# A change to a kernel

A Trainium2 kernel in raw Bass. Each change is traced through the code before it is run; then its result is given, and at the end why.

## The inputs

From the reference program:

~~~python
D_MODEL = 1024
BATCH = 1
SEQ = 256
DEPTH = 2
GRID_W = 64
CTX_LEN = 256
NORM_EPS = 1e-6
RW_HEAD_DIM = 64
RW_DIM = D_MODEL // 2
RW_HEADS = RW_DIM // RW_HEAD_DIM
RW_LORA_W = 32
RW_LORA_A = 32
RW_LORA_G = 96
RW_GN_EPS = 64e-5
RW_COLS = 3 * RW_DIM + 2 * RW_LORA_W + 2 * RW_LORA_A + RW_LORA_G
RW_SPLITS = (RW_DIM, 2 * RW_DIM, 3 * RW_DIM, 3 * RW_DIM + 2 * RW_LORA_W, 3 * RW_DIM + 2 * RW_LORA_W + 2 * RW_LORA_A)
MB_HEAD_DIM = 64
MB_DIM = D_MODEL // 2
MB_HEADS = MB_DIM // MB_HEAD_DIM
MB_GROUPS = 2
MB_STATE = 128
MB_CONV = 5
MB_CHUNK = 128
MB_XBC = MB_DIM + 2 * MB_GROUPS * MB_STATE
MB_COLS = MB_DIM + MB_XBC + 2 * MB_HEADS
MB_SPLITS = (MB_DIM, MB_DIM + MB_XBC)
MIX_IN = RW_COLS + MB_COLS
MIX_OUT = RW_DIM + MB_DIM
NA_HEAD_DIM = 64
NA_HEADS = D_MODEL // NA_HEAD_DIM
NA_KH = 8
NA_KW = 16
NA_QB = 16
NA_KB = 32
D_FF = 2816
N_EXPERTS = 8
TOP_K = 2
CHUNK = 64
D_CONV = D_MODEL // 4
CONV_WIDTH = 31
SB_HEAD_DIM = 64
D_SB = D_MODEL // 2
RET_HEAD_DIM = 64
def setup_inputs(seed=0):
    out = dict(first_inputs(seed))
    for name, value in second_inputs(seed + 1).items():
        if name != "x":
            out[name + "_2"] = value
    return out
def setup_inputs(seed=0):
    import zlib
    import numpy as np
    out = dict(_drawn_inputs(seed))
    spreads = {}
    factors = {'rw_w_up': 3.576,
     'rw_gn_w': 3.758,
     'rw_gn_b': 3.299,
     'mb_conv_b': 3.106,
     'mb_d': 3.45,
     'na_rpb': 5.68,
     'moe_router_b': 3.271,
     'ffn1_norm_2': 4.341,
     'conv_b_2': 3.772,
     'conv_ln_g_2': 33.862,
     'conv_ln_b_2': 35.234,
     'ret_norm_g_2': 38.741,
     'ffn2_norm_2': 5.532,
     'final_norm_2': 8.339}
    for name, (base, spread) in spreads.items():
        noise = np.random.default_rng([zlib.crc32(name.encode()), seed]).standard_normal(out[name].shape)
        drawn = base * np.exp(spread * noise) if base else spread * noise
        out[name] = jnp.asarray(drawn.astype(out[name].dtype))
    for name, factor in factors.items():
        out[name] = (out[name] * factor).astype(out[name].dtype)
    return out
~~~

## The kernel

This version passes the check below. Parts that the changes do not touch are left out, as marked.

~~~python
from contextlib import ExitStack
import numpy as np
import concourse.bass as bass
from concourse import mybir
F32 = mybir.dt.float32
F32R = mybir.dt.float32r
ACT = mybir.ActivationFunctionType
ALU = mybir.AluOpType
AX = mybir.AxisListType
P = 128
D = 1024
KT = D // P
SEG = 256
CTX, LAT = 0, 1
T2 = 2 * SEG
DFF = 2816
FT = DFF // P
NE = 8
RING = 3
LEAD = 2
EPS = 1e-6
E05 = float(np.exp(np.float32(-0.5)))
RC = 64
NRC = SEG // RC
RLEV = 5
MC = 128
NMC = T2 // MC
CONV2 = 31
GS = 32
NX = 15
SLOTS = (NE + NX) * GS
NQ = 6
FSTEP = 256
NSTEP = DFF // FSTEP
SETS1 = NSTEP * KT
SETS = SETS1 + 2 * FT
SET_RING = 3
X_ACT = ((0,), (4, 5), (8, 9), (12,))
X_DVE = ((1, 2, 3), (6, 7), (10, 11), (13, 14))
BIG = 1e30
PARAMS = [("b_ada", 96), ("n_mix", 16), ("n_ffn", 16), ("n_fin", 8), ("mu_p", 14), ("mu_n", 14),
          ("w0", 8), ("a0", 8), ("kk", 4), ("ka", 4), ("rk", 8), ("gnw", 4), ("gnb", 4),
          ("cw", 40), ("cb", 8), ("mbd", 4), ("mbn", 4), ("dtb", 1), ("alog", 1),
          ("n1", 16), ("nm", 16), ("n2", 16), ("c2w", 124), ("c2b", 4), ("c2g", 4), ("c2bb", 4),
          ("rtg", 4), ("nf2", 8), ("eps", 1), ("rb", 8), ("rw", 64), ("sel", 2)]
COL = {}
_c = 0
for _n, _w in PARAMS:
    COL[_n] = (_c, _c + _w)
    _c += _w
NPAR = _c
CONSTS = [("ident", 128), ("ones", 128), ("bones", 128), ("i64", 64),
          ("mx", 256), ("lv", 2 * (RLEV + 1) * 2 * 64), ("scan64", 1024),
          ("scan128", 512), ("mssd", 256)]
CCOL = {}
_c = 0
for _n, _w in CONSTS:
    CCOL[_n] = (_c, _c + _w)
    _c += _w
NCON = _c
CONSTS_B = [("iota", 16), ("tri", 128), ("smask", 128), ("rot", 128), ("cos", 256), ("sin", 256),
            ("dret", 4 * 384)]
BCOL = {}
_c = 0
for _n, _w in CONSTS_B:
    BCOL[_n] = (_c, _c + _w)
    _c += _w
NCONB = _c
STREAM = [("w_in", 27), ("w_out", 8), ("ffn_ctx", 3 * FT), ("ffn_lat", 3 * FT), ("qkv", 24),
          ("na_out", 8)]
for _l in range(2):
    STREAM += [(f"f1_{_l}", 3 * FT), (f"in_{_l}", 24), (f"out_{_l}", 8), (f"f2_{_l}", 3 * FT)]
ADA_EARLY = 16
ADA_LATE = 80
ADA_RING = 8
BASE = {}
_c = 0
for _n, _w in STREAM:
    BASE[_n] = _c
    _c += _w
NTILES = _c + LEAD
SECOND = {"tok_ps": ("mod_ps", 1), "moe_rank": ("tot_ps", 1), "gat_ps": ("mb_ss", 1), "h_silu": ("tm_ps", 1),
          "sp_ps": ("xtm_ps", 1), "x_acc": ("btm_ps", 1), "tok_hi": ("cv", 1), "x_act": ("dt_l", 1),
          "y_hi": ("aneg", 1), "sp_sb": ("dt_u", 1), "moe_a": ("dt_rows", 1), "moe_mask": ("dt_abs", 1),
          "tok_lo": ("dt_w", 1), "x_dve": ("mb_sq", 2), "onehot": ("mb_ms", 1), "y_out": ("mb_done", 1),
          "routing": ("lora", 32), "lg_ps": ("etot", 1), "r_dif": ("dec_rows", 1), "r_exp": ("row_ps", 2),
          "extra_id": ("row_sb", 2), "gates": ("xdd", 6), "gt_act": ("y_pe", 8), "gt_dve": ("y_sb", 4),
          "x_out": ("st_ps", 6), "slot_ps": ("g_ps", 8), "slot_sb": ("mb_rt", 1), "moe_free": ("mb_r", 1), "x_scaled": ("e1", 16),
          "r_ready": ("e2", 16), "r_ps": ("dd", 16)}
def build(nc, io):
    with ExitStack() as es:
        cursor = [nc.sbuf_base + (-nc.sbuf_base) % 64]
        def sb(name, shape, dt=F32, at=None):
            size = int(np.prod(shape[1:])) * 4
            off = cursor[0] if at is None else at
            if at is None:
                cursor[0] += (size + 31) // 32 * 32
            assert off + size <= nc.sbuf_usable_end, (name, off + size)
            return nc.alloc_sbuf_tensor_at(name, list(shape), dt, offset=off)
        ring0 = cursor[0]
        raw = sb("w_raw", [P, RING, 1024])
        whi = sb("w_hi", [P, RING, 1024], F32R)
        wlo = sb("w_lo", [P, RING, 1024], F32R)
        hT = sb("hT", [P, KT, T2])
        g_at = cursor[0]
        g_hi = sb("g_hi", [P, 2, SEG], F32R)
        g_lo = sb("g_lo", [P, 2, SEG], F32R)
        g_f = sb("g_f", [P, 2, SEG])
        sil = sb("sil", [P, 2, SEG])
        rs = sb("rs", [P, T2])
        mod = sb("mod", [P, 96, 2])
        gsm = sb("gsm", [P, 4, KT, 2])
        par = sb("par", [P, NPAR])
        ident = sb("ident", [P, 128])
        ones = sb("ones", [P, 128])
        bones = sb("bones", [P, 128])
        area = cursor[0]
        a_hi = sb("a_hi", [P, KT, T2], F32R)
        a_lo = sb("a_lo", [P, KT, T2], F32R)
        arena = cursor[0]
        END = nc.sbuf_usable_end // 64 * 64
        def lay(start, items):
            out = []
            for name, shape in items:
                out.append(sb(name, shape, at=start))
                start += (int(np.prod(shape[1:])) * 4 + 31) // 32 * 32
            return out + [start]
        zrw, con, zx, zg, zdt, m0 = lay(arena, [
            ("zrw", [P, 14, 2, 260]), ("con", [P, NCON - 384]), ("zx", [P, 8, 2, 260]),
            ("zg", [P, 4, T2]), ("zdt", [P, T2])])
        zx_at = m0 - (4 * T2 + T2 + 8 * 520) * 4
        ps = es.enter_context(nc.psum_tensor("ps", [P, 8, 512], F32))
        def pc(name, i=0, n=None):
            a, b = COL[name]
            return par[:, a + i:(a + i + n) if n else b]
        def cc(name):
            a, b = CCOL[name]
            return con[:, a - 384:b - 384]
        class Signal:
            def __init__(self, name):
                first, self.start = SECOND.get(name, (None, 0))
                self.sem = S(first).sem if first else es.enter_context(nc.semaphore(name))
                self.taken = {}
                self.one = (self.sem, 1)
                self.dma = (self.sem, 16)
            def next(self, who, n=1):
                self.taken[who] = self.taken.get(who, self.start) + n
                return self.sem, self.taken[who]
        names = {}
        def S(name):
            if name not in names:
                names[name] = Signal(name)
            return names[name]
        ada_raw = sb("ada_raw", [P, ADA_EARLY, 1024], at=zx_at)
        ada_late = sb("ada_late", [P, ADA_RING, 1024], at=ring0 + 4096)
        deep_loaded = [S(f"deep_loaded{i}") for i in range(6)]
        raw_loaded = [S(f"raw_loaded{i}") for i in range(RING)]
        hi_ready, lo_ready, tile_used = S("hi_ready"), S("lo_ready"), S("tile_used")
        act_evac, dve_evac = S("act_evac"), S("dve_evac")
        block = es.enter_context(nc.Block())
        def repeat(eng, n, unroll, body, first=0):
            full = (n - first) // unroll
            if full >= 2:
                with eng.Fori(0, full) as i:
                    for j in range(unroll):
                        body(i * unroll + (first + j), j)
            else:
                full = 0
            for t in range(first + full * unroll, n):
                body(t, (t - first) % unroll)
        def one(t):
# ... lines 172 to 202 left out
        def head_order(tiles, order=tuple(range(KT))):
# ... lines 204 to 213 left out
        def run_tiles(eng, who, base, count, after=None, t0=0, ahead=0, short=0):
# ... lines 215 to 460 left out
        def dve_ffn_late(dve, link, base, F):
            g0 = gcount["dve"]
            gcount["dve"] += F
            def hidden(f, th3, tout, par_):
                dve.wait_ge(tile_used.sem, used(base, th3))
                nc.vector.tensor_tensor(xr[:, par_, :, :], ps[:, 4 + 2 * par_:6 + 2 * par_, 0:SEG],
                                        bc(rs[:, 0:SEG].unsqueeze(1), [P, 2, SEG]), ALU.mult
# ... lines 468 to 574 left out
        def bc(ap, shape):
            return ap.broadcast_to(list(shape))
# ... lines 577 to 603 left out
        def dve_norm(dve, link, seg, work, gain, shift, final=None, full=None, early=None):
# ... lines 605 to 652 left out
        def dve_norm2(dve, link, gain, shift, early, between=None):
# ... lines 654 to 709 left out
        def pe_cols(row, bank, col):
            for c in range(KT):
                last = nc.tensor.matmul(ps[:, bank, col + 2 * c:col + 2 * c + 2], row[:, c * P:(c + 1) * P], pc("sel"),
# ... lines 713 to 741 left out
        def modulation(eng, link, j0, n, src):
            link(eng.tensor_tensor(mod[:, j0:j0 + n, :], src, bc(pc("b_ada", j0, n).unsqueeze(2), [P, n, 2]), ALU.add))
        def norm_gain(eng, link, L, h):
# ... lines 745 to 748 left out
            link(eng.tensor_tensor(dst, dst, bc(g.unsqueeze(2), [P, KT, 2]), ALU.mult))
# ... lines 750 to 796 left out
        def dve_resid(dve, link, base, count, segs, coef, splits=8, ahead=0):
# ... lines 798 to 824 left out
        def dve_ffn_out(dve, link, base, F, seg, coef, normed=True):
# ... lines 826 to 833 left out
        wm, cm_, wm_b, cm_b, hin, _ = lay(area, [
            ("wm", [P, 2, 512]), ("cm_", [P, 2, 512]), ("wm_b", [P, 2, 512]), ("cm_b", [P, 2, 512]),
# ... lines 836 to 844 left out
        wms, cms = (wm, wm_b), (cm_, cm_b)
# ... lines 846 to 938 left out
        def dve_dt_scan(dve, link):
            link(nc.vector.tensor_scalar(dt_u, dt_z, pc("alog", 0, 1)[0:DT], -1.0, ALU.mult, ALU.mult))
            link(nc.vector.tensor_tensor_scan(dt_w, cc("scan128")[0:DT], dt_u, 0.0, ALU.mult, ALU.add))
            tot = dt_ch(dt_w)[:, :, MC - 1:MC]
            link(nc.vector.tensor_tensor(dt_ch(dt_l), bc(tot, [DT, NMC, MC]), dt_ch(dt_w), ALU.subtract))
        def dve_dt_back(dve, link):
            b = dt_b
            link(nc.vector.tensor_tensor(du[b], dw[b], du[b], ALU.subtract))
            link(nc.vector.tensor_tensor(dt_ch(dw[b]), bc(dt_ch(dw[b])[:, :, MC - 1:MC], [8, NMC, MC]),
                                         dt_ch(du[b]), ALU.subtract))
            link(nc.vector.tensor_copy(dl_[b], du[b]))
        def dve_dt_rows(dve, link):
            b = dt_b
            dg = e1[0:DT, 0:NMC * DT].rearrange("p (c j) -> p c j", c=NMC)
            link(nc.vector.tensor_copy(dg, bc(ident[0:DT, 0:DT].unsqueeze(1), [DT, NMC, DT])))
            f = slice(0, 32)
            link(nc.vector.tensor_tensor(dg[f], dg[f], bc(dt_ch(dw[f])[:, :, MC - 1:MC], [32, NMC, DT]), ALU.mult))
            nc.vector.tensor_tensor(dg[b], dg[b], bc(dt_ch(dw[b])[:, :, 0:1], [8, NMC, DT]), ALU.mult
# ... lines 957 to 1026 left out
        def dve_states(dve, link):
# ... lines 1028 to 1030 left out
            def weighted(i):
# ... lines 1032 to 1034 left out
                nc.vector.tensor_tensor(heads8(xdt[:, i % 2, :]), heads8(xtm[:, c, :]),
                                        bc(tw[:, c, 32 * d:32 * d + 8].unsqueeze(2), [P, 8, 64]), ALU.mult
                                        ).then_inc(*S("xdd").one)
            def add_state(i):
# ... lines 1039 to 1044 left out
                link(nc.vector.tensor_tensor(dst, heads8(hin[:, d, c, :]),
                                             bc(et[:, c, 32 * d:32 * d + 8].unsqueeze(2), [P, 8, 64]), ALU.mult))
# ... lines 1047 to 1075 left out
        def dve_ssd(dve, link):
            y_pe = S("y_pe").sem
            for n, (c, g) in enumerate(STEPS):
                cs = slice(c * MC, (c + 1) * MC)
                gb, db = (1, 2) if n % 2 == 0 else (5, 6)
                dve.wait_ge(*S("g_ps").next("dve"))
                link(nc.vector.tensor_tensor(gm[:], bc(ps[:, gb, 0:P].unsqueeze(1), [P, 2, P]),
                                             cc("mssd").rearrange("p (d t) -> p d t", d=2), ALU.mult))
                if n >= 2:
                    dve.wait_ge(y_pe, n - 1)
                for d in range(2):
                    dve.wait_ge(*S("e1").next("dve"))
                    h0 = 32 * d + 4 * g
                    link(nc.vector.tensor_tensor(h4(cms[n % 2][:, d, :]), h4(e1s[d][:]),
                                                 bc(xct(6 + g)[:, cs].unsqueeze(1), [P, 4, MC]), ALU.mult))
                    link(nc.vector.tensor_tensor(h4(dds[d][:]), h4(ps[:, db + d, :]),
                                                 bc(tmv[:, 1, c, h0:h0 + 4].unsqueeze(2), [P, 4, MC]), ALU.subtract))
                    nc.vector.tensor_scalar(dds[d][:], dds[d][:], 0.0, None, ALU.min).then_inc(*S("dd").one)
                if g == 0:
                    if c:
                        dve.wait_ge(y_pe, n)
                    for d in range(2):
                        link(nc.vector.tensor_tensor(heads8(xdt[:, d, :]), heads8(xtm[:, c, :]),
                                                     bc(tmv[:, 0, c, 32 * d:32 * d + 8].unsqueeze(2), [P, 8, 64]),
                                                     ALU.mult))
                for d in range(2):
                    dve.wait_ge(*S("e2").next("dve"))
                    nc.vector.tensor_tensor(h4(wms[n % 2][:, d, :]), h4(e1s[d][:]),
                                            bc(gm[:, d, :].unsqueeze(1), [P, 4, MC]), ALU.mult
                                            ).then_inc(*S("wm").one)
                dve.wait_ge(*S("wm").next("dve", 2))
            dve.wait_ge(y_pe, len(STEPS))
        def act_ssd(act):
# ... lines 1109 to 1113 left out
            for n, (c, g) in enumerate(STEPS):
                db = 2 if n % 2 == 0 else 6
                for d in range(2):
                    act.wait_ge(*S("bc_ps").next("act"))
                    if n:
                        act.wait_ge(*S("wm").next("act"))
# ... lines 1120 to 1126 left out
            act.wait_ge(*S("wm").next("act", 2))
        def pe_ssd(pe):
            def prepare(n):
                c, g = STEPS[n]
                cs = slice(c * MC, (c + 1) * MC)
                gb, db = (1, 2) if n % 2 == 0 else (5, 6)
                nc.tensor.matmul(ps[:, gb, 0:P], xct(4 + g)[:, cs], xct(6 + g)[:, cs], start=True, stop=True
                                 ).then_inc(*S("g_ps").one)
                for d in range(2):
                    for h in range(4):
                        j = 32 * d + 4 * g + h
                        last = nc.tensor.matmul(ps[:, db + d, h * MC:(h + 1) * MC],
                                                ident[0:DT, j:j + 1].broadcast_to([DT, P]), dw[0:DT, cs],
                                                start=True, stop=True)
                    last.then_inc(*S("bc_ps").one)
            prepare(0)
            for n, (c, g) in enumerate(STEPS):
                if n + 1 < len(STEPS):
                    prepare(n + 1)
                pe.wait_ge(*S("wm").next("pe", 2))
# ... lines 1147 to 1220 left out
        ar, bt, kt, _ = lay(area, [("ar", [P, 2, 4, NRC, 2, RC]), ("bt", [P, 2, 4, SEG]), ("kt", [P, 2, 4, SEG])])
        bon, st, dls, t0_ = lay(zx_at, [
            ("bon", [P, 4, SEG]), ("st", [P, 2, 4, RC]), ("dls", [P, 2, 4, NRC])])
# ... lines 1224 to 1228 left out
        br, kr, tt, xs, nl, btt, ktt, vtt, rh, uu, _r = lay(t0_, [
            ("br", [P, 2, 4, P]), ("kr", [P, 2, 4, P]), ("tt", [P, 2, 2, 4, RC]),
            ("xs", [P, 2, 4, RC]), ("nl", [P, 2, 2, 4, RC]), ("btt", [P, 2, 4, RC]),
            ("ktt", [P, 2, 4, RC]), ("vtt", [P, 2, 4, RC]), ("rh", [P, 2, 4, RC]), ("uu", [P, 2, 4, RC])])
# ... lines 1233 to 1248 left out
        def dve_keys(dve, link, seg):
            kk4 = bc(pc("kk").unsqueeze(2), [P, 4, SEG])
# ... lines 1251 to 1271 left out
        def dve_rwprep(dve, link, seg):
            last = seg - 1
            zr, zk = (zseg(slice(4 * q, 4 * q + 4), seg) for q in range(2))
            if seg == CTX:
                link(nc.vector.memset(st[:], 0.0))
# ... lines 1277 to 1282 left out
            flc = lambda a: a.rearrange("p m (c l) -> p (m c) l", l=RC)
            for d in range(2):
                ld, cu = ldd[d], cud[d]
                dve.wait_ge(*S("wa_sig").next("dve"))
                link(nc.vector.tensor_tensor_scan(fl(cu[:]), cc("scan64"), fl(ld[:]), 0.0, ALU.mult, ALU.add))
                tot = dls[:, d, :, :].rearrange("p m c -> p (m c)")
                link(nc.vector.tensor_copy(tot, flc(cu[:])[:, :, RC - 1:RC].rearrange("p a o -> p (a o)")))
                if d == 0:
                    link(nc.vector.tensor_tensor(fl(ld[:]), fl(cu[:]), fl(ld[:]), ALU.subtract))
                else:
                    link(nc.vector.tensor_tensor(flc(cu[:]), bc(tot.unsqueeze(2), [P, 16, RC]), flc(cu[:]), ALU.subtract))
# ... lines 1294 to 1306 left out
            c4 = lambda a: a.rearrange("p m (c l) -> p m c l", l=RC)
            for d in range(2):
# ... lines 1309 to 1311 left out
                for m in range(4):
                    link(nc.vector.scalar_tensor_tensor(
                        ar[:, d, m, :, 0, :], c4(kn[:])[:, m], -1.0, c4(exc[:])[:, m], ALU.mult, ALU.mult))
                    link(nc.vector.tensor_tensor(ar[:, d, m, :, 1, :], c4(zr)[:, m], c4(ee[:])[:, m], ALU.mult))
                link(nc.vector.tensor_tensor(ee[:], kn[:], ic[:], ALU.mult))
                link(nc.vector.tensor_tensor(bt[:, d, :, :], ee[:], inc[:], ALU.mult))
# ... lines 1318 to 1322 left out
        def dve_bonus(dve, link, seg, n):
            if n < 2:
                rk = bc(pc("rk", 4 * n, 4).unsqueeze(2), [P, 4, SEG])
# ... lines 1326 to 1345 left out
        def act_lora_sig(act, d):
            act.wait_ge(*S("wa_ps").next("act"))
            for m in range(4):
                cs = slice((m % 2) * SEG, (m % 2 + 1) * SEG)
                nc.scalar.activation(ldd[d][:, m, :], ps[:, 4 + m // 2, cs], ACT.Sigmoid, bias=pc("w0", 4 * d + m, 1))
                last = nc.scalar.activation(icd[d][:, m, :], ps[:, 6 + m // 2, cs], ACT.Sigmoid,
# ... lines 1352 to 1358 left out
                act_lora_sig(act, 1)
                act_key_root(act, 2)
                act_rwout_root(act, CTX)
            g0 = (3, 6)[seg]
            for d in range(2):
                act.wait_ge(*S("rw_dec").next("act"))
                inc, exc = (cud[0], ldd[0]) if d == 0 else (ldd[1], cud[1])
                nc.scalar.activation(eed[d][:], inc[:], ACT.Exp, scale=-E05)
                nc.scalar.activation(exc[:], exc[:], ACT.Exp, scale=-E05)
                nc.scalar.activation(dls[:, d, :, :], dls[:, d, :, :], ACT.Exp, scale=-E05).then_inc(*S("rw_e").one)
                act.wait_ge(*S("rw_e").next("act"))
                nc.scalar.activation(inc[:], inc[:], ACT.Exp, scale=E05).then_inc(*S("rw_exp").one)
                if d == 0:
                    if seg == CTX:
                        act_late_cols(act, 2)
                    act_late_rows(act, g0)
            for g in range(g0, (4, 9)[seg]):
                act_late_cols(act, g)
                act_late_rows(act, g + 1)
            if seg == CTX:
                act_late_cols(act, 4)
                act_lora_in(act, LAT)
        def pe_lora_up(seg, d):
            for m in range(4):
                cs = slice((m % 2) * SEG, (m % 2 + 1) * SEG)
                for q in range(2):
                    rows = slice(64 * q + 32 * d, 64 * q + 32 * d + 32)
                    last = nc.tensor.matmul(ps[:, 4 + 2 * q + m // 2, cs], lora[rows, m * P:(m + 1) * P],
                                            zseg(12, seg, rows), start=True, stop=True)
            last.then_inc(*S("wa_ps").one)
        def pe_rwprep(pe, seg):
            if seg == LAT:
                pe_late_rows(pe, 5, 6)
                pe.wait_ge(*S("st_done").next("pe", 2))
                pe_bonus_sum(pe)
                pe_rwout_sum(pe, "ln_in", y_back(CTX), "ln_mu")
                pe.wait_ge(*S("lw_act").next("pe", 2))
                pe_late_free(pe, 5)
                pe_lora_up(seg, 0)
                pe.wait_ge(*S("bon_in").next("pe"))
                pe.wait_ge(*S("kk_sq").next("pe"))
                pe_head_sums(bs, 2).then_inc(*S("kk_ps").one)
                pe_late_cols(pe, 5, 3)
            pe.wait_ge(*S("wa_sig").next("pe"))
            pe_lora_up(seg, 1)
            if seg == LAT:
                pe_rwout_var(pe, CTX)
            else:
                pe.wait_ge(*S("kk_r").next("pe"))
                pe_head_spread(bs[:, 0, :], 2).then_inc(*S("kk_sp").one)
                pe_late_cols(pe, 2, 0)
                pe.wait_ge(S("late_mod").sem, 3)
                pe_late_rows(pe, 3, 0)
            pe.wait_ge(*S("wa_sig").next("pe"))
            if seg == LAT:
                pe_late_rows(pe, 6, 6)
                pe.wait_ge(S("late_mod").sem, 6)
                pe.wait_ge(*S("kk_r").next("pe"))
                pe_head_spread(bs[:, 0, :], 2).then_inc(*S("kk_sp").one)
                pe_rwout_spread(pe, CTX)
                pe.wait_ge(*S("kn_done").next("pe"))
                pe_rwout_gate(pe, CTX)
            for g in range((3, 6)[seg], (4, 9)[seg]):
                pe_late_cols(pe, g, 4)
                pe_late_rows(pe, g + 1, 6)
            if seg == CTX:
                pe_late_cols(pe, 4, 4)
                pe.wait_ge(S("late_mod").sem, 5)
            else:
                pe_late_free(pe, 9)
        def hp(e):
            return slice(64 * e, 64 * e + 64)
        def pairs(fn):
            for d in range(2):
                for m in range(4):
                    for e in range(2):
                        last = fn(d, m, e)
            return last
        def heads_of(d, fn):
            for m in range(4):
# ... lines 1439 to 1444 stand in the diff
            ch = (n, NRC - 1 - n)
            cs = [slice(c * RC, (c + 1) * RC) for c in ch]
            if n == 0:
                pe.wait_ge(*S("rw_prep").next("pe"))
            for d in range(2):
                if n > 0:
                    pe.wait_ge(*S("st_done").next("pe"))
                both = lambda d, m, e: ar[hp(e), d, m, ch[d], :, :].rearrange("p q l -> p (q l)")
                heads_of(d, lambda d, m, e: nc.tensor.matmul(
                    ps[hp(e), d, m * P:(m + 1) * P], bt[hp(e), d, m, cs[d]], both(d, m, e), start=True, stop=True))
                heads_of(d, lambda d, m, e: nc.tensor.matmul(
# ... lines 1456 to 1461 stand in the diff
                                                       ident[hp(e), hp(e)], start=True, stop=True)
                      ).then_inc(*S("bkv_ps").one)
            pe.wait_ge(*S("tm_sb").next("pe"))
            pairs(lambda d, m, e: nc.tensor.matmul(ps[hp(e), 6, col(m, d)], zseg(8 + m, seg, hp(e))[:, cs[d]],
                                                   ident[hp(e), hp(e)], start=True, stop=True)
                  ).then_inc(*S("bkv_ps").one)
# ... lines 1468 to 1498 stand in the diff
                nc.tensor.matmul(o, st[hp(e), d, m, :], ar[hp(e), d, m, ch[d], 1, :], start=True, stop=False)
                nc.tensor.matmul(o, uu[hp(e), d, m, :], br[hp(e), d, m, RC:2 * RC], start=False, stop=False)
                return nc.tensor.matmul(o, vtt[hp(e), d, m, :], kr[hp(e), d, m, RC:2 * RC], start=False, stop=True)
            def ss(d, m, e):
                o = ps[hp(e), 2 + d, col(m)]
                nc.tensor.matmul(o, btt[hp(e), d, m, :], uu[hp(e), d, m, :], start=True, stop=False)
                return nc.tensor.matmul(o, ktt[hp(e), d, m, :], vtt[hp(e), d, m, :], start=False, stop=True)
            for d in range(2):
                pe.wait_ge(*S("u_sb").next("pe"))
                heads_of(d, yy).then_inc(*S("yr_ps").one)
                heads_of(d, ss).then_inc(*S("s_ps").one)
        def bank(i, half=0, n=4):
            return ps[:, i, half * 256:half * 256 + n * RC].rearrange("p (m l) -> p m l", l=RC)
        def act_solve(act, n):
            for dst, b_ in ((btt, 6), (ktt, 7), (vtt, 6)):
                act.wait_ge(*S("bkv_ps").next("act"))
                nc.scalar.activation(dst[:].rearrange("p d m l -> p (d m l)"), ps[:, b_, :], ACT.Copy
                                     ).then_inc(*S("tm_sb").one)
            for lv in range(RLEV):
                for d in range(2):
                    act.wait_ge(*S("x_ps").next("act"))
                    nc.scalar.activation(xs[:, d, :, :], bank(d), ACT.Copy).then_inc(*S("x_sb").one)
            for d in range(2):
                act.wait_ge(*S("rh_ps").next("act"))
                nc.scalar.activation(rh[:, d, :, :], bank(4 + d), ACT.Copy).then_inc(*S("rh_sb").one)
            for d in range(2):
                act.wait_ge(*S("u_ps").next("act"))
                nc.scalar.activation(uu[:, d, :, :], bank(6 + d), ACT.Copy).then_inc(*S("u_sb").one)
        def dve_solve(dve, link, seg, n):
# ... lines 1528 to 1534 stand in the diff
            dve_bonus(dve, link, seg, n)
            for d in range(2):
# ... lines 1537 to 1548 stand in the diff
                dve.sem_inc(S("lv_in").sem, 1)
            for lv in range(RLEV):
                if lv < RLEV - 1:
                    for d in range(2):
                        link(mask_n(lv + 1, d))
                for d in range(2):
                    dve.wait_ge(*S("t_ps").next("dve"))
                    if lv < RLEV - 1:
                        t2_ = tt[:, d, :, :, :].rearrange("p s m l -> p (s m) l")
                        link(nc.vector.tensor_tensor(t2_, t2_, bank(2 + d, 0, 8), ALU.add))
                        dve.sem_inc(S("lv_in").sem, 1)
                    else:
                        nc.vector.tensor_tensor(tt[:, d, 1, :, :], tt[:, d, 1, :, :], bank(2 + d, 1), ALU.add
                                                ).then_inc(*S("tT_done").one)
            for d in range(2):
                dve.wait_ge(*S("yr_ps").next("dve"))
                c = ch[d]
                if d == 0:
                    dst = o0[:, 0:4, seg * SEG + c * RC:seg * SEG + (c + 1) * RC]
                else:
                    dst = y_back(seg)[:, :, c * RC:(c + 1) * RC]
                link(nc.vector.tensor_copy(dst, bank(d)))
                dve.wait_ge(*S("s_ps").next("dve"))
                link(nc.vector.tensor_tensor(st[:, d, :, :], st[:, d, :, :], bank(2 + d), ALU.add))
                link(nc.vector.tensor_tensor(st[:, d, :, :], st[:, d, :, :],
                                             bc(dls[:, d, :, ch[d]:ch[d] + 1], [P, 4, RC]), ALU.mult))
                dve.sem_inc(S("st_done").sem, 1)
        def dve_rwout_sum(dve, link, seg):
            link(nc.vector.tensor_tensor(y_back(seg), y_back(seg), o0[:, 0:4, seg_cols(seg)], ALU.add))
            dve.sem_inc(S("ln_in").sem, 1)
        def dve_rwout_centre(dve, link, seg):
            yb = y_back(seg)
            dve.wait_ge(*S("ln_mu").next("dve"))
            for b_ in range(2):
                link(nc.vector.scalar_tensor_tensor(halves(yb, b_), bank2(b_), -1.0 / 64, halves(yb, b_), ALU.mult, ALU.add))
            link(nc.vector.tensor_tensor(y_sq(seg), yb, yb, ALU.mult))
            dve.sem_inc(S("ln_sq").sem, 1)
        def dve_rwout_var(dve, link, seg):
            dve.wait_ge(*S("ln_var").next("dve"))
            link(nc.vector.tensor_scalar(y_sq(seg)[:, 0, :], ps[:, 0, 0:SEG], 1.0 / 64, 64e-5, ALU.mult, ALU.add))
            dve.sem_inc(S("ln_ve").sem, 1)
        def dve_rwout_inverse(dve, link, seg):
            dve.wait_ge(*S("ln_rt").next("dve"))
            link(nc.vector.reciprocal(y_sq(seg)[:, 0, :], y_sq(seg)[:, 0, :]))
            dve.sem_inc(S("ln_r").sem, 1)
        def dve_rwout_end(dve, link, seg):
            y, yb = o0[:, 0:4, seg_cols(seg)], y_back(seg)
            dve.wait_ge(*S("ln_sp").next("dve"))
            for b_ in range(2):
                link(nc.vector.tensor_tensor(halves(yb, b_), halves(yb, b_), bank2(b_), ALU.mult))
            for m in range(4):
                link(nc.vector.tensor_scalar(yb[:, m, :], yb[:, m, :], pc("gnw", m, 1), pc("gnb", m, 1),
                                             ALU.mult, ALU.add))
            link(nc.vector.tensor_tensor(yb, yb, bon[:], ALU.add))
            dve.wait_ge(*S("gate_ps").next("dve"))
            for b_ in range(2):
                link(nc.vector.tensor_tensor(halves(y, b_), halves(yb, b_), bank2(2 + b_), ALU.mult))
        def pe_rwout_sum(pe, ready, src, out):
            pe.wait_ge(*S(ready).next("pe"))
            for b_ in range(2):
                last = nc.tensor.matmul(bank2(b_), bones[:], halves(src, b_), start=True, stop=True)
            last.then_inc(*S(out).one)
        def pe_rwout_var(pe, seg):
            pe.wait_ge(*S("ln_sq").next("pe"))
            pe_head_sums(y_sq(seg), 0).then_inc(*S("ln_var").one)
        def pe_rwout_spread(pe, seg):
            pe.wait_ge(*S("ln_r").next("pe"))
            pe_head_spread(y_sq(seg)[:, 0, :], 0).then_inc(*S("ln_sp").one)
        def pe_rwout_gate(pe, seg):
            for m in range(4):
                last = nc.tensor.matmul(ps[:, 2 + m // 2, (m % 2) * SEG:(m % 2 + 1) * SEG], gup[:, m * P:(m + 1) * P],
                                        zseg(13, seg), start=True, stop=True)
            last.then_inc(*S("gate_ps").one)
        def act_rwout_root(act, seg):
            act.wait_ge(*S("ln_ve").next("act"))
            nc.scalar.activation(y_sq(seg)[:, 0, :], y_sq(seg)[:, 0, :], ACT.Sqrt).then_inc(*S("ln_rt").one)
        OUT_PARTS = ([(k, slice(0, T2)) for k in range(4, 8)] + [(k, seg_cols(CTX)) for k in range(4)]
                     + [(k, seg_cols(LAT)) for k in range(4)])
        def act_out_hi(act, parts):
            act.wait_ge(*S("o_ready").next("act"))
            for k, c in parts:
                nc.scalar.activation(a_hi[:, k, c], o0[:, k, c], ACT.Copy).then_inc(*S("ohi").one)
        def dve_out_lo(dve, parts):
            for k, c in parts:
                dve.wait_ge(*S("ohi").next("dve"))
                nc.vector.tensor_tensor(a_lo[:, k, c], o0[:, k, c], a_hi[:, k, c].bitcast(F32),
                                        ALU.subtract).then_inc(*S("alo_ready").one)
        def dve_rwout(dve, link, seg):
            dve_rwout_sum(dve, link, seg)
            dve.sem_inc(S("o_ready").sem, 1)
            dve_bonus_sum(dve, link, seg)
            dve_out_lo(dve, OUT_PARTS[0:4])
            dve_rwout_centre(dve, link, seg)
            dve_out_lo(dve, OUT_PARTS[4:8])
            dve_rwout_var(dve, link, seg)
            dve_rwout_inverse(dve, link, seg)
            dve_rwout_end(dve, link, seg)
# ... lines 1646 to 1704 left out
        def a_block(k, tt):
            c = slice(tt * P, (tt + 1) * P)
            return a_hi[:, k, c], a_lo[:, k, c]
        def pe_values(pe, base):
            for t in range(8):
# ... lines 1710 to 1713 left out
                for k in (2 * (t % 4), 2 * (t % 4) + 1):
                    c = slice((k % 2) * 512, (k % 2 + 1) * 512)
                    for tt in range(4):
                        last = pe_triple(ps[:, 4 * half + tt, :], a_block(k, tt),
# ... lines 1718 to 1720 left out
        def act_values(act, base):
            for t in range(8):
                n = base + t + LEAD
                act_split(act, n, n // RING, n % RING)
                if t % 4 == 3:
                    act.wait_ge(tile_used.sem, used(base, t))
                    for tt in range(4):
                        nc.scalar.activation(vT[:, tt, (t // 4) * 512:(t // 4 + 1) * 512], ps[:, 4 * (t // 4) + tt, :],
# ... lines 1729 to 1750 left out
        def pe_attn(pe, evac0):
            pe.wait_ge(act_evac.sem, evac0)
            def scores(p):
# ... lines 1754 to 1756 left out
                for e in range(2):
                    last = nc.tensor.matmul(ps[:, sbanks(p) + e, :], qT[hp(e), m, q], kT[hp(e), m, :],
# ... lines 1759 to 1769 left out
            def values(p):
# ... lines 1771 to 1774 left out
                for kt_ in range(4):
                    for e in range(2):
                        h = 2 * m + e
                        last = nc.tensor.matmul(ps[hp(e), 4 + m % 2, q], vT[:, kt_, h * 64:(h + 1) * 64],
# ... lines 1779 to 1941 left out
        def dve_router(dve, link):
# ... lines 1943 to 1945 left out
            col = lambda i: wv[:, 2 * i:2 * i + 2].unsqueeze(2)
            b8 = lambda i: bc(col(i), [P, 2, NE])
            link(nc.vector.tensor_tensor(lgt[:], ps[:, 5, 0:16].rearrange("p (a e) -> p a e", a=2),
                                         bc(pc("rb").unsqueeze(1), [P, 2, NE]), ALU.add))
# ... lines 1950 to 1967 left out
            link(nc.vector.tensor_tensor(t87[:], bc(count.unsqueeze(2), [P, NE, NE - 1]),
                                         bc(steps32.unsqueeze(1), [P, NE, NE - 1]), ALU.is_gt))
# ... lines 1970 to 1974 left out
            link(nc.vector.tensor_tensor(slt[:], slt[:], bc(dlt[:].unsqueeze(1), [P, 2, NE]), ALU.mult))
# ... lines 1976 to 1986 left out
            which = slotno[:, 0:NX].unsqueeze(2)
            link(nc.vector.tensor_tensor(t15[:], bc(oin[:].unsqueeze(1), [P, NX, NE]), bc(which, [P, NX, NE]),
# ... lines 1989 to 1992 left out
        def dve_gates(dve, link):
            col = lambda i: wv[:, 2 * i:2 * i + 2].unsqueeze(2)
            b8 = lambda i: bc(col(i), [P, 2, NE])
# ... lines 1996 to 2002 left out
            chosen = bc(xid[:].unsqueeze(2), [P, NX, NE])
            for tt_ in range(2):
                link(nc.vector.tensor_tensor(t15[:], chosen, bc(iota2[:, 0:NE].unsqueeze(1), [P, NX, NE]), ALU.is_equal))
                link(nc.vector.tensor_tensor(t15[:], t15[:], bc(lgt[:, tt_:tt_ + 1, :], [P, NX, NE]), ALU.mult))
# ... lines 2007 to 2263 left out
        def pe_mix2(pe, l):
# ... lines 2265 to 2298 left out
            def ret_scores(h):
# ... lines 2300 to 2304 left out
                q, k = rt_[hp(e), m, :], rt_[hp(e), 2 + m, :]
# ... lines 2306 to 2308 left out
            def ret_outputs():
                pe.wait_ge(*S("re_sc").next("pe", 2))
                evacuated(11)
                for h in range(4):
                    m, e = h // 2, h % 2
                    vc = slice(512 + h * 64, 512 + (h + 1) * 64)
                    nc.tensor.matmul(ps[hp(e), 3 + m, 0:256], v2[:, 0, vc], rsc[:, h, 0:256],
                                     start=True, stop=False, skip_group_check=True)
                    last = nc.tensor.matmul(ps[hp(e), 3 + m, 128:256], v2[:, 1, vc], rsc[:, h, 256:384],
# ... lines 2318 to 2327 left out
            def scores(m):
# ... lines 2329 to 2333 left out
                for e in range(2):
                    b_ = 2 * (m % 2) + e
                    q, k = z2[hp(e), 4 + m, :], z2[hp(e), 8 + m, :]
# ... lines 2337 to 2354 left out
            def outputs(m):
                pe.wait_ge(*S("sk_w").next("pe"))
                for e in range(2):
                    vc, s = slice((2 * m + e) * 64, (2 * m + e + 1) * 64), wv2[:, m % 2, e, :]
                    nc.tensor.matmul(ps[hp(e), 2 * (m % 2), 0:256], v2[:, 0, vc], s[:, 0:256],
                                     start=True, stop=False, skip_group_check=True)
                    last = nc.tensor.matmul(ps[hp(e), 2 * (m % 2), 128:256], v2[:, 1, vc], s[:, 256:384],
# ... lines 2362 to 2405 left out
            def bank(t):
                return ps[:, 5 + (base + t) % RING, 0:SEG]
# ... lines 2408 to 2477 left out
        def dve_mix2(dve, link, l):
# ... lines 2479 to 2506 left out
            for t in range(IN2):
# ... lines 2508 to 2525 left out
                if t == 8:
                    dve.wait_ge(act_evac.sem, e0 + 8)
                    link(nc.vector.tensor_tensor(rt_[:], z2[:, 12:16, :], bc(cb("cos").unsqueeze(1), [P, 4, SEG]), ALU.mult))
                    taps(1)
                if t == 9:
                    dve.wait_ge(*S("rt_ps").next("dve"))
                    sn = bc(cb("sin").unsqueeze(1), [P, 2, SEG])
# ... lines 2533 to 2572 left out
                if t == 22:
# ... lines 2574 to 2577 left out
                    link(nc.vector.tensor_tensor(yc[:], yc[:], bc(rs[:, 0:SEG].unsqueeze(1), [P, 2, SEG]), ALU.mult))
# ... lines 2579 to 2796 left out
def consts_a():
    i = np.arange(RC)
    ident = np.eye(P, dtype=np.float32)
    bones = np.kron(np.eye(2), np.ones((64, 64)))
    i64 = np.tile(np.eye(RC), (2, 1))
    s, t = i[:, None], i[None, :]
    mx = np.concatenate([s < t, s <= t, s > t, s >= t], 1)
    lv = np.zeros((2, RLEV + 1, 2, RC, RC))
    for v in range(RLEV + 1):
        m = 1 << v
        low = (s // (2 * m) == t // (2 * m)) & ((s // m) % 2 == 1) & ((t // m) % 2 == 0)
        for d in range(2):
            nn = low if d == 0 else low.T
            lv[0, v, d], lv[1, v, d] = nn, nn.T
    lv = lv.transpose(3, 0, 1, 2, 4).reshape(RC, -1)
    scan64 = np.tile((np.arange(1024) % RC != 0).astype(np.float32), (P, 1))
# ... lines 2813 to 2815 left out
    two = lambda a: np.tile(a, (2, 1))
    return np.concatenate([ident, np.ones((P, P)), bones, i64, two(mx), two(lv), scan64, scan128, mssd],
# ... lines 2818 to 2839 left out
        same = s // 64 == t // 64
# ... lines 2841 to 2933 left out
~~~

## The check

Each version is built for the chip and then run in the instruction-level simulator with its race detector on. The run must end, and the outputs must be finite and agree with the reference within bounds. A version can fail by a data race, a semaphore race, a deadlock, NaN or inf, wrong values, a read of memory that it has not written, or a refusal by the build. The simulator fills memory that was never written with NaN and refuses most reads of bytes that still belong to an earlier tile.

## Change 1, to the kernel above

~~~diff
--- before.py
+++ after.py
@@ -1439,6 +1439,8 @@
                 for e in range(2):
                     last = fn(d, m, e)
             return last
+        def far(m, e):
+            return hp(e if m % 2 == 0 else 1 - e)
         def col(m, half=0):
             return slice((half * 4 + m) * RC, (half * 4 + m + 1) * RC)
         def pe_solve(pe, seg, n):
@@ -1456,6 +1458,9 @@
                     ps[hp(e), 2 + d, m * P:(m + 1) * P], kt[hp(e), d, m, cs[d]], both(d, m, e), start=True, stop=True))
                 heads_of(d, lambda d, m, e: nc.tensor.matmul(
                     ps[hp(e), 4 + d, col(m)], ar[hp(e), d, m, ch[d], 0, :], bt[hp(e), d, m, cs[d]],
+                    start=True, stop=True))
+                heads_of(d, lambda d, m, e: nc.tensor.matmul(
+                    ps[far(m, e), 4 + d, col(m, 1)], bt[hp(e), d, m, cs[d]], ar[hp(e), d, m, ch[d], 0, :],
                     start=True, stop=True)).then_inc(*S("n_ps").one)
             for b_, src in ((6, bt), (7, kt)):
                 pairs(lambda d, m, e: nc.tensor.matmul(ps[hp(e), b_, col(m, d)], src[hp(e), d, m, cs[d]],
@@ -1468,31 +1473,31 @@
             for lv in range(RLEV):
                 for d in range(2):
                     pe.wait_ge(*S("lv_in").next("pe"))
-                    heads_of(d, lambda d, m, e: nc.tensor.matmul(ps[hp(e), d, col(m)], nl[hp(e), lv % 2, d, m, :],
+                    heads_of(d, lambda d, m, e: nc.tensor.matmul(ps[far(m, e), d, col(m)], nl[hp(e), lv % 2, d, m, :],
                                                                  tt[hp(e), d, 0, m, :], start=True, stop=True)
                              ).then_inc(*S("x_ps").one)
                 for d in range(2):
                     pe.wait_ge(*S("x_sb").next("pe"))
                     if lv < RLEV - 1:
                         heads_of(d, lambda d, m, e: nc.tensor.matmul(
-                            ps[hp(e), 2 + d, col(m)], tt[hp(e), d, 1, m, :], xs[hp(e), d, m, :],
+                            ps[hp(e), 2 + d, col(m)], tt[far(m, e), d, 1, m, :], xs[far(m, e), d, m, :],
                             start=True, stop=True))
                     heads_of(d, lambda d, m, e: nc.tensor.matmul(
-                        ps[hp(e), 2 + d, col(m, 1)], xs[hp(e), d, m, :], tt[hp(e), d, 1, m, :],
+                        ps[far(m, e), 2 + d, col(m, 1)], xs[far(m, e), d, m, :], tt[far(m, e), d, 1, m, :],
                         start=True, stop=True)).then_inc(*S("t_ps").one)
             pe.wait_ge(*S("tm_sb").next("pe", 2))
             def rhs(d, m, e):
-                nc.tensor.matmul(ps[hp(e), 4 + d, col(m)], ar[hp(e), d, m, ch[d], 0, :], st[hp(e), d, m, :],
+                nc.tensor.matmul(ps[far(m, e), 4 + d, col(m)], ar[hp(e), d, m, ch[d], 0, :], st[hp(e), d, m, :],
                                  start=True, stop=False)
-                return nc.tensor.matmul(ps[hp(e), 4 + d, col(m)], kr[hp(e), d, m, 0:RC], vtt[hp(e), d, m, :],
+                return nc.tensor.matmul(ps[far(m, e), 4 + d, col(m)], kr[hp(e), d, m, 0:RC], vtt[hp(e), d, m, :],
                                         start=False, stop=True)
             for d in range(2):
                 heads_of(d, rhs).then_inc(*S("rh_ps").one)
             for d in range(2):
                 pe.wait_ge(*S("tT_done").next("pe"))
                 pe.wait_ge(*S("rh_sb").next("pe"))
-                heads_of(d, lambda d, m, e: nc.tensor.matmul(ps[hp(e), 6 + d, col(m)], tt[hp(e), d, 1, m, :],
-                                                             rh[hp(e), d, m, :], start=True, stop=True)
+                heads_of(d, lambda d, m, e: nc.tensor.matmul(ps[hp(e), 6 + d, col(m)], tt[far(m, e), d, 1, m, :],
+                                                             rh[far(m, e), d, m, :], start=True, stop=True)
                          ).then_inc(*S("u_ps").one)
             def yy(d, m, e):
                 o = ps[hp(e), d, col(m)]
@@ -1528,7 +1533,7 @@
             ch = (n, NRC - 1 - n)
             lvm = cc("lv").rearrange("p (s v d l) -> p s v d l", s=2, v=RLEV + 1, d=2)
             mx = cc("mx").rearrange("p (d l) -> p d l", d=2)
-            e4 = bc(cc("i64").unsqueeze(1), [P, 4, RC])
+            e8 = bc(cc("i64").unsqueeze(1), [P, 8, RC])
             def mask_n(lv, d):
                 return nc.vector.tensor_tensor(nl[:, lv % 2, d, :, :], br[:, d, :, 0:RC],
                                                bc(lvm[:, 1, lv + 1, d, :].unsqueeze(1), [P, 4, RC]), ALU.mult)
@@ -1537,12 +1542,11 @@
                 dve.wait_ge(*S("n_ps").next("dve"))
                 b4 = lambda i: ps[:, i, :].rearrange("p (m l) -> p m l", m=4)
                 link(nc.vector.tensor_tensor(br[:, d, :, :], b4(d), bc(mx[:, d, :].unsqueeze(1), [P, 4, P]), ALU.mult))
-                link(nc.vector.tensor_tensor(tt[:, d, 0, :, :], bank(4 + d),
-                                             bc(lvm[:, 0, 0, d, :].unsqueeze(1), [P, 4, RC]), ALU.mult))
-                link(nc.vector.tensor_tensor(tt[:, d, 0, :, :], tt[:, d, 0, :, :], e4, ALU.add))
-                link(nc.vector.tensor_tensor(tt[:, d, 1, :, :], br[:, d, :, 0:RC],
-                                             bc(lvm[:, 1, 0, d, :].unsqueeze(1), [P, 4, RC]), ALU.mult))
-                link(nc.vector.tensor_tensor(tt[:, d, 1, :, :], tt[:, d, 1, :, :], e4, ALU.add))
+                for s in range(2):
+                    link(nc.vector.tensor_tensor(tt[:, d, s, :, :], bank(4 + d, s),
+                                                 bc(lvm[:, s, 0, d, :].unsqueeze(1), [P, 4, RC]), ALU.mult))
+                t2_ = tt[:, d, :, :, :].rearrange("p s m l -> p (s m) l")
+                link(nc.vector.tensor_tensor(t2_, t2_, e8, ALU.add))
                 link(nc.vector.tensor_tensor(kr[:, d, :, :], b4(2 + d), bc(mx[:, d, :].unsqueeze(1), [P, 4, P]),
                                              ALU.mult))
                 link(mask_n(0, d))
~~~

### Trace

1. Hunks in diff order.
- Hunk 1 adds `far(m, e)`: `hp(e)` for even m, `hp(1 - e)` for odd m.
- Hunk 2 moves the `n_ps` increment to a new batch, `ps[far(m, e), 4 + d, col(m, 1)]`, made from `bt` and `ar` on `hp(e)`; it touches banks 4 and 5, columns 256..511.
- Hunk 3 moves the level product X to `far` in banks 0 and 1, reads `tt[.., 1, ..]` and `xs` on `far`, and writes banks 2 and 3 on `hp(e)` (half 0) and `far` (half 1). It also puts `rhs` on `far` in banks 4 and 5, and has the `u` product read `tt` and `rh` on `far`.
- Hunk 4 replaces `e4` with `e8`.
- Hunk 5 builds both halves of `tt` from `bank(4 + d, s)` and adds the identity once over `[P, 8, 64]`.

2. `far` with numbers. m=0: e=0 gives 0..63, e=1 gives 64..127. m=1: e=0 gives 64..127, e=1 gives 0..63. m=2 is like 0 and m=3 like 1. For each m the two heads still cover all 128 partitions, so every byte of a `[P, 4, 64]` view is written.

3. Does the new batch compute what `tt[:, d, 1]` held before? Previously it was `br[:, d, :, 0:RC]` times `lvm[:, 1, 0, d]`, where `br` came from `bt`.T @ `ar` column part 0, masked by `mx`. The new operands are lhsT=`bt`, rhs=`ar[.., 0, :]`, the same product. The `mx` mask is now skipped: for d=0 it is `s < t`, and `lv[1, 0, 0]` is `low.T`, which lies strictly above the diagonal; for d=1 it is `s > t` and the mask is `low`. Each level mask lies inside the `mx` mask, so the result is equal. `two(lv)` repeats the mask on both partition halves, so a swapped head gets the right one.

4. Column match: `col(1, 1)` is (4+1)*64 = 320..383. `bank(4 + d, 1)` is columns 256..511 viewed as m by 64, so m=1 is 320..383. The largest, m=3, ends at 512, inside the bank.

5. Is the identity step right? `bc(cc("i64").unsqueeze(1), [P, 8, RC])` matches `t2_`, viewed as `(s m) l`, which the later level update already uses. `two`-style tiling of `i64` (`np.tile(np.eye(RC), (2, 1))`) serves both halves. `dve_solve` is printed in full and has no remaining use of `e4`. Each VectorE instruction here has one PSUM input, which is legal.

6. Partition trace through one level, m=1, e=0. `nl` and `tt[.., 0]` on 0..63 give X on 64..127. ACT copies `xs[:, d] <- bank(d)` partition for partition, so `xs` sits on 64..127. Half 0 uses `tt[far, d, 1]` and `xs[far]`, both on 64..127, and writes 0..63, where `tt[.., 0]` lives. Half 1 uses the same rows and writes 64..127, where `tt[.., 1]` lives. The update adds `bank(2 + d, 0, 8)` in place. All agree; level 4 adds only `bank(2 + d, 1)`, again on `far`.

7. The end: `rhs` reads `ar`, `st`, `kr`, `vtt` on `hp(e)` and writes `far`; ACT copies that to `rh` on `far`; `u` reads `tt` and `rh` on `far` and writes `hp(e)`, so `uu` is where `yy` and `ss` expect it. Every matmul has its two inputs on the same rows. Values hold as dataflow.

8. Semaphores. `n_ps` still rises once per d, now on the later batch. MATMULs complete in program order, by the Trainium skill's TensorE page, so both halves of bank 4 are written before DVE's `n_ps` wait passes. No other count that another engine waits for moves. For n > 0, `st_done` is waited before the batches; VectorE raises it after its linked reads of `bank(4 + d, 1)`, and it follows `yr_ps` and `s_ps`, which follow ACT's copies to `rh`, so columns 256..511 are not rewritten under a reader. For n=0, `rw_prep` stands in that place; part of its producer is left out, but the old code already rewrote half 0 of banks 4 and 5 after it.

9. Accumulation: in `rhs` the two matmuls of a head are adjacent, and the next head's `start=True` clears bits only after the pair was issued. With (m=0, e=1) closing on 64..127 and (m=1, e=0) opening there, no open group loses its bits.

10. Next question: which array tiles write which bank? K is 64, so rows 0..63 and 64..127 are distinct row tiles. The printed old batches all had rows `hp(e)` and output `hp(e)`: row tile 0 only reached quadrants 0 and 1, row tile 1 only quadrants 2 and 3. In the new batch, d=0, bank 4, the order is:
- (0,0): rows 0..63 -> partitions 0..63
- (0,1): rows 64..127 -> 64..127
- (1,0): rows 0..63 -> 64..127
- (1,1): rows 64..127 -> 0..63
- (2,0): rows 0..63 -> 0..63, and so on to (3,1): rows 64..127 -> 0..63.

Trips (0,1) and (1,0) are neighbours on the queue, come from different row tiles, and write the same bank on the same quadrants 2 and 3, columns 256..319 and 320..383.

11. Does anything separate them? `heads_of` issues them back to back with no `wait_ge`; the only increment is on the last. Queue order is not enough here: the Trainium skill's PSUM page states that different row tiles cannot access one PSUM bank at the same time, that software must synchronise them, and that two such writes into one bank and quadrant raise `PSUM_COLLISION`. Its TensorE page has matmuls on distinct row groups starting about 4 ns apart, while 64 columns take longer to stream, so the two overlap. Ordered completion does not prevent that overlap. Disjoint columns do not help either, since a collision is by bank and quadrant.

12. The same pattern recurs in the level loop: X in bank d has rows `hp(e)` to `far`; banks 2 and 3 have rows `far` to `hp(e)`, for instance (0,1) rows 64..127 -> 64..127 followed by (1,0) rows 64..127 -> 0..63 and (0,0) rows 0..63 -> 0..63 just before. In half 1 of banks 2 and 3 row and output agree, so that batch is clean alone. `rhs` in banks 4 and 5 and `u` in banks 6 and 7 cross as well.

13. Does other printed code lean on crossing row tiles? The attention scores put each e in its own bank, `sbanks(p) + e`, the later ones use `b_ = 2 * (m % 2) + e`, and `pe_lora_up` gives each row group q its own bank, `4 + 2 * q + m // 2`. None of these shares a bank and quadrant between row tiles in one run, so the crossing is new with this change.

14. Weighing: arithmetic, layout, masks and semaphore counts close. What stays open is the unordered pair of TensorE writes from two row tiles into bank 4, quadrants 2 and 3, first met in the new batch of `pe_solve` at n=0, d=0, between (0,1) and (1,0). Finite wrong values would come behind it. The forecast is a PSUM bank conflict; the doubt is whether the detector treats two writes of one engine as unordered.

Verdict before the run: it fails with a data race (chance of passing: 34 in 100).

### Result

The version failed with a data race.

~~~text
PsumBankConflict: PSUM bank conflict (core 0): PE WRITE(ps) and the earlier PE WRITE(ps) both use PSUM bank 4, partitions 64-95, and nothing orders them: the earlier instruction is PE instruction #1139 and engine PE is only synchronized with PE instructions through #1113. PSUM collision: two Tensor Engine matmuls from different row tiles (stationary operands at SBUF partitions 64 and 0, tiling mode 64x64) write the same PSUM bank quadrant (partitions 64-127 and 64-127) without ordering. The PE array runs different row tiles of one tiling mode concurrently; on trn2 this is NRT error 1004 (PSUM_COLLISION) at 4 or more fp32 columns per matmul and silently wrong sums at 1-2 columns.
Prior Instruction I-2104 :  PE Matmult out=[dt.float32@ps_set+264448:[[4096, 64], [1, 64]]] in=[dt.float32@ar_98_set+262144:[[4096, 64], [1, 64]], dt.float32@bt_99_set+131072:[[2048, 64], [1, 64]]] start_tensor_calc=True stop_tensor_calc=True tile_size=(64, 64) tile_position=(64, 64) 
Current Instruction I-2105 :  PE Matmult out=[dt.float32@ps_set+264512:[[4096, 64], [1, 64]]] in=[dt.float32@ar_98_set+512:[[4096, 64], [1, 64]], dt.float32@bt_99_set+256:[[2048, 64], [1, 64]]] start_tensor_calc=True stop_tensor_calc=True tile_size=(64, 64) tile_position=(0, 64) 
~~~

## Trying a fix

Steps 10 to 12 hold. I-2104 is head (0,1), rows 64-127, columns 256-319; I-2105 is (1,0), rows 0-63, columns 320-383; both write bank 4, partitions 64-127, through `far`. Every crossed odd-m product needs a bank apart from straight ones, while the four-tile placement stays.

~~~diff
--- before.py
+++ after.py
@@ -1461,7 +1461,8 @@
                     start=True, stop=True))
                 heads_of(d, lambda d, m, e: nc.tensor.matmul(
-                    ps[far(m, e), 4 + d, col(m, 1)], bt[hp(e), d, m, cs[d]], ar[hp(e), d, m, ch[d], 0, :],
+                    ps[far(m, e), 4 + d + 2 * (m % 2), col(m, 1)], bt[hp(e), d, m, cs[d]], ar[hp(e), d, m, ch[d], 0, :],
                     start=True, stop=True)).then_inc(*S("n_ps").one)
             for b_, src in ((6, bt), (7, kt)):
+                pe.wait_ge(*S("lv_in").next("pe"))
                 pairs(lambda d, m, e: nc.tensor.matmul(ps[hp(e), b_, col(m, d)], src[hp(e), d, m, cs[d]],
                                                        ident[hp(e), hp(e)], start=True, stop=True)
@@ -1473,6 +1474,8 @@
             for lv in range(RLEV):
                 for d in range(2):
-                    pe.wait_ge(*S("lv_in").next("pe"))
-                    heads_of(d, lambda d, m, e: nc.tensor.matmul(ps[far(m, e), d, col(m)], nl[hp(e), lv % 2, d, m, :],
+                    if lv:
+                        pe.wait_ge(*S("lv_in").next("pe"))
+                    heads_of(d, lambda d, m, e: nc.tensor.matmul(ps[far(m, e), d + 4 * (m % 2), col(m)],
+                                                                 nl[hp(e), lv % 2, d, m, :],
                                                                  tt[hp(e), d, 0, m, :], start=True, stop=True)
                              ).then_inc(*S("x_ps").one)
@@ -1481,5 +1484,5 @@
                     if lv < RLEV - 1:
                         heads_of(d, lambda d, m, e: nc.tensor.matmul(
-                            ps[hp(e), 2 + d, col(m)], tt[far(m, e), d, 1, m, :], xs[far(m, e), d, m, :],
+                            ps[hp(e), 2 + d + 2 * (m % 2), col(m)], tt[far(m, e), d, 1, m, :], xs[far(m, e), d, m, :],
                             start=True, stop=True))
                     heads_of(d, lambda d, m, e: nc.tensor.matmul(
@@ -1488,7 +1491,8 @@
             pe.wait_ge(*S("tm_sb").next("pe", 2))
             def rhs(d, m, e):
-                nc.tensor.matmul(ps[far(m, e), 4 + d, col(m)], ar[hp(e), d, m, ch[d], 0, :], st[hp(e), d, m, :],
+                o = ps[far(m, e), 4 + d - 4 * (m % 2), col(m)]
+                nc.tensor.matmul(o, ar[hp(e), d, m, ch[d], 0, :], st[hp(e), d, m, :],
                                  start=True, stop=False)
-                return nc.tensor.matmul(ps[far(m, e), 4 + d, col(m)], kr[hp(e), d, m, 0:RC], vtt[hp(e), d, m, :],
+                return nc.tensor.matmul(o, kr[hp(e), d, m, 0:RC], vtt[hp(e), d, m, :],
                                         start=False, stop=True)
             for d in range(2):
@@ -1497,5 +1501,6 @@
                 pe.wait_ge(*S("tT_done").next("pe"))
                 pe.wait_ge(*S("rh_sb").next("pe"))
-                heads_of(d, lambda d, m, e: nc.tensor.matmul(ps[hp(e), 6 + d, col(m)], tt[far(m, e), d, 1, m, :],
+                heads_of(d, lambda d, m, e: nc.tensor.matmul(ps[hp(e), 6 + d - 2 * (m % 2), col(m)],
+                                                             tt[far(m, e), d, 1, m, :],
                                                              rh[far(m, e), d, m, :], start=True, stop=True)
                          ).then_inc(*S("u_ps").one)
@@ -1515,4 +1520,6 @@
         def bank(i, half=0, n=4):
             return ps[:, i, half * 256:half * 256 + n * RC].rearrange("p (m l) -> p m l", l=RC)
+        def alt(ap, j):
+            return ap.rearrange("p (a o) l -> p a o l", o=2)[:, :, j, :]
         def act_solve(act, n):
             for dst, b_ in ((btt, 6), (ktt, 7), (vtt, 6)):
@@ -1523,11 +1530,17 @@
                 for d in range(2):
                     act.wait_ge(*S("x_ps").next("act"))
-                    nc.scalar.activation(xs[:, d, :, :], bank(d), ACT.Copy).then_inc(*S("x_sb").one)
+                    for j in range(2):
+                        last = nc.scalar.activation(alt(xs[:, d, :, :], j), alt(bank(d + 4 * j), j), ACT.Copy)
+                    last.then_inc(*S("x_sb").one)
             for d in range(2):
                 act.wait_ge(*S("rh_ps").next("act"))
-                nc.scalar.activation(rh[:, d, :, :], bank(4 + d), ACT.Copy).then_inc(*S("rh_sb").one)
+                for j in range(2):
+                    last = nc.scalar.activation(alt(rh[:, d, :, :], j), alt(bank(4 + d - 4 * j), j), ACT.Copy)
+                last.then_inc(*S("rh_sb").one)
             for d in range(2):
                 act.wait_ge(*S("u_ps").next("act"))
-                nc.scalar.activation(uu[:, d, :, :], bank(6 + d), ACT.Copy).then_inc(*S("u_sb").one)
+                for j in range(2):
+                    last = nc.scalar.activation(alt(uu[:, d, :, :], j), alt(bank(6 + d - 2 * j), j), ACT.Copy)
+                last.then_inc(*S("u_sb").one)
         def dve_solve(dve, link, seg, n):
             ch = (n, NRC - 1 - n)
@@ -1543,7 +1556,9 @@
                 b4 = lambda i: ps[:, i, :].rearrange("p (m l) -> p m l", m=4)
                 link(nc.vector.tensor_tensor(br[:, d, :, :], b4(d), bc(mx[:, d, :].unsqueeze(1), [P, 4, P]), ALU.mult))
-                for s in range(2):
-                    link(nc.vector.tensor_tensor(tt[:, d, s, :, :], bank(4 + d, s),
-                                                 bc(lvm[:, s, 0, d, :].unsqueeze(1), [P, 4, RC]), ALU.mult))
+                link(nc.vector.tensor_tensor(tt[:, d, 0, :, :], bank(4 + d),
+                                             bc(lvm[:, 0, 0, d, :].unsqueeze(1), [P, 4, RC]), ALU.mult))
+                for j in range(2):
+                    link(nc.vector.tensor_tensor(alt(tt[:, d, 1, :, :], j), alt(bank(4 + d + 2 * j, 1), j),
+                                                 bc(lvm[:, 1, 0, d, :].unsqueeze(1), [P, 2, RC]), ALU.mult))
                 t2_ = tt[:, d, :, :, :].rearrange("p s m l -> p (s m) l")
                 link(nc.vector.tensor_tensor(t2_, t2_, e8, ALU.add))
@@ -1559,6 +1574,8 @@
                     dve.wait_ge(*S("t_ps").next("dve"))
                     if lv < RLEV - 1:
-                        t2_ = tt[:, d, :, :, :].rearrange("p s m l -> p (s m) l")
-                        link(nc.vector.tensor_tensor(t2_, t2_, bank(2 + d, 0, 8), ALU.add))
+                        for j in range(2):
+                            t0j = alt(tt[:, d, 0, :, :], j)
+                            link(nc.vector.tensor_tensor(t0j, t0j, alt(bank(2 + d + 2 * j), j), ALU.add))
+                        link(nc.vector.tensor_tensor(tt[:, d, 1, :, :], tt[:, d, 1, :, :], bank(2 + d, 1), ALU.add))
                         dve.sem_inc(S("lv_in").sem, 1)
                     else:
~~~

Straight and crossed outputs now use different banks in all five products. Each change of role in a bank follows an existing semaphore chain. The two first `lv_in` waits move before the `bkv_ps` writes, so VectorE finishes reading crossed outputs in banks 6 and 7 first; their counts stay equal. The risks are the strided `alt` views, a left-out user of the borrowed banks and extra `link` counts. Passing is likely. Chance of passing: 81 in 100.

The patched version passed the check.

The run confirms that the patched kernel passes; it was not run on a chip. The patch cures the fault: within each of the five products crossed and straight outputs use separate banks, and a semaphore wait stands before a bank passes from one kind to the other; `far` and the `e8` add stay. It gives up the early start of the `bkv_ps` transposes, which now wait for `lv_in`, and the single update of both `tt` halves, now three instructions; the ScalarE copies to `xs`, `rh` and `uu` are now two each. No run tested a bank move or the moved waits alone.

## Why change 1 failed

The rule is in the message and on the Trainium skill's PSUM page: different row tiles of one tiling mode may not write one bank and quadrant at the same time, and software must order them. Disjoint columns and in-order completion do not help.

In the printed batches of `pe_solve` the passing kernel writes `hp(e)` from rows `hp(e)`, so there each row tile keeps to its own two quadrants.

A chip would be harmed: the page reports error 1004 at four or more columns, and these matmuls write 64.

The trace in hindsight. The forecast was right. Step 10 decided it by listing (0,1) and (1,0) with rows and outputs; step 11 supplied the rule.

One step is false. Step 5 says "Each VectorE instruction here has one PSUM input"; the identity add takes `t2_` and `e8`, both in SBUF, so it has none. At most one holds.

Step 8 for n=0 and step 13's claim that the crossing is new lean partly on left-out lines. Step 14's doubt about two writes of one engine is settled for this case: the detector counts two TensorE writes from different row tiles of one tiling mode into one bank and quadrant as unordered when no wait or explicit drain stands between them.

The first run stopped at the new batch, so it did not show the further crossings of step 12.

To carry over. When a change moves a matmul's output partitions or the rows of its operands, list the row tile and output quadrant of each matmul in issue order, and look for two row tiles writing one bank and quadrant with no wait between them.
